# A change to a kernel

A Trainium2 kernel in Tile. Each change is traced through the code before it is run; then its result is given, and at the end why.

## The inputs

From the reference program:

~~~python
D_MODEL = 1024
BATCH = 1
SEQ = 256
DEPTH = 1
CHUNK = 64
CONV_K = 4
GDN_HEADS = D_MODEL // 128
GDN_DK = 128
GDN_DV = 128
GDN_QK = GDN_HEADS * GDN_DK
GDN_V = GDN_HEADS * GDN_DV
GDN_CONV_CH = 2 * GDN_QK + GDN_V
SSD_P = 64
SSD_HEADS = D_MODEL // SSD_P
SSD_G = 2
SSD_N = 128
SSD_INNER = SSD_HEADS * SSD_P
SSD_BC = SSD_G * SSD_N
SSD_CONV_CH = SSD_INNER + 2 * SSD_BC
MIX_WIDTH = GDN_V + SSD_INNER
IN_WIDTH = GDN_CONV_CH + GDN_V + 2 * GDN_HEADS + SSD_INNER + SSD_CONV_CH + SSD_HEADS
N_EXPERTS = 32
TOP_K = 4
D_FF = D_MODEL
SWIGLU_ALPHA = 1.702
SWIGLU_LIMIT = 7.0
EXPERT_BLOCK = 128
EPS = 1e-6
_first_inputs = first_inputs
_narrow_inputs = first_inputs
NSA_HEADS = 8
NSA_KV_GROUPS = 2
NSA_HEADS_PER_GROUP = NSA_HEADS // NSA_KV_GROUPS
NSA_HEAD_DIM = 64
CMP_BLOCK = 32
CMP_STRIDE = 16
CMP_RATIO = CMP_BLOCK // CMP_STRIDE
CMP_HIDDEN = 256
SLC_BLOCK = 64
SLC_TOPK = 16
WINDOW = 512
Q_BLOCK = 128
GLA_HEADS = 4
GLA_KEY_DIM = 64
GLA_VAL_DIM = 128
GLA_RANK = 16
def setup_inputs(seed=0):
    out = dict(first_inputs(seed))
    for name, value in second_inputs(seed + 1).items():
        if name != "x":
            out[name + "_2"] = value
    return out
def setup_inputs(seed=0):
    import zlib
    import numpy as np
    out = dict(_drawn_inputs(seed))
    spreads = {}
    factors = {'ssd_d': 8.0,
     'g_mix_2': 8.0,
     'cmp_pos_k_2': 38.218,
     'cmp_w1_k_2': 4.803,
     'cmp_b1_k_2': 64.0,
     'cmp_w2_k_2': 4.559,
     'cmp_b2_k_2': 64.0,
     'cmp_pos_v_2': 33.275,
     'cmp_b1_v_2': 33.64,
     'cmp_b2_v_2': 33.611,
     'gla_b_a_2': 8.0,
     'gla_norm_g_2': 8.0,
     'g_ffn_2': 5.455,
     'b_grp_2': 64.0,
     'b_exp_2': 24.296,
     'g_final_2': 8.287}
    for name, (base, spread) in spreads.items():
        noise = np.random.default_rng([zlib.crc32(name.encode()), seed]).standard_normal(out[name].shape)
        drawn = base * np.exp(spread * noise) if base else spread * noise
        out[name] = jnp.asarray(drawn.astype(out[name].dtype))
    for name, factor in factors.items():
        out[name] = (out[name] * factor).astype(out[name].dtype)
    return out
~~~

## The kernel

This version passes the check below. Parts that the changes do not touch are left out, as marked.

~~~python
import math
from contextlib import ExitStack
from collections import deque
import numpy as np
import concourse.bass as bass
import concourse.tile as tile
from concourse import mybir
from concourse.bass import ds
from concourse._compat import with_exitstack
F32 = mybir.dt.float32
F32R = mybir.dt.float32r
I32 = mybir.dt.int32
# ... lines 13 to 17 left out
P = 128
T = 256
D = 1024
KD = 8
NEG = -1e30
EPS = 1e-6
# ... lines 24 to 32 left out
    same = (row // 64) == (col // 64)
# ... lines 34 to 58 left out
def _pack(blocks):
    off, cols, o = {}, [], 0
# ... lines 61 to 93 left out
CA_OFF, CA = _pack(_consts_a())
CB_OFF, CB = _pack(_consts_b())
CM_OFF, CM = _pack(_masks())
W_CHUNK = 2048
class Stream:
    def __init__(self, nc):
        self.nc = nc
        self.todo, self.live, self.free = deque(), deque(), deque()
        self.held = deque()
# ... lines 103 to 114 left out
        if slot[0] in self.out:
# ... lines 116 to 121 left out
    def add(self, phase, src, shape, parts=None, split=False):
        self.todo.append((phase, src, shape, parts, split))
    def fill(self):
        while self.todo and len(self.live) < self.cap:
            phase, src, shape, parts, split = self.todo[0]
            slot = next((f for f in self.free if phase in f[1]), None)
            if slot is None:
                return
            self.free.remove(slot)
            self.todo.popleft()
            t = slot[0].tile([P, W_CHUNK], F32, tag="w", bufs=slot[1][phase], name="w")
            n = 1
            for d in shape:
                n *= d
            v = t[:, :n]
            if len(shape) == 2:
                v = v.rearrange("p (a b) -> p a b", a=shape[0])
            for i, ps in parts or [(slice(None), src)]:
                self.nc.sync.dma_start(v[i], ps)
            self.live.append((t[:, :n] if split else v, slot, split))
    def get(self, split=False):
        self.fill()
        if not split:
            v, slot = self._next(False)
            self.held.append(slot)
# ... lines 147 to 152 stand in the diff
    def _next(self, split):
        for i, (v, slot, sp) in enumerate(self.live):
            if sp == split:
                del self.live[i]
                return v, slot
        return None
    def _split(self):
        t = self._next(True)
        if t is None:
            return None
        v = self.splitter(t[0])
        self.give(t[1])
        return v
    def take(self):
        return self.held.pop()
    def give(self, slot):
        self._free(slot)
        self.fill()
    def done(self, n=1):
        for _ in range(n):
            self._free(self.held.popleft())
        self.fill()
# ... lines 175 to 179 left out
    def tile(self, shape, dt, tag=None, name=None, **kw):
        tag = tag or name
        return self.pools[tag not in self.left].tile(list(shape), dt, tag=tag, name=name or tag, **kw)
# ... lines 183 to 186 left out
def run_all(*gens):
    for _ in turns(*gens):
        pass
def turns(*gens):
    gens = list(gens)
    while gens:
        for g in list(gens):
            if next(g, gens) is gens:
                gens.remove(g)
        yield
def chain(*gens):
    for g in gens:
        yield from g
def weave(main, *sides):
    due = [0.0] * len(sides)
    for _ in main:
        for i, (g, rate) in enumerate(sides):
            due[i] += rate
            while due[i] >= 1:
                due[i] -= 1
                next(g, None)
def kernel_body(ctx, tc, ins, consts, out):
    nc = tc.nc
    k = K()
    pc = ctx.enter_context(tc.tile_pool(name="pc", bufs=1))
    pw = ctx.enter_context(tc.tile_pool(name="pw", bufs=N1))
    ps_cm = tc.tile_pool(name="psA", bufs=1, space=PSUM, reuse_waits="tile")
    cur = {"ps": ps_cm.__enter__(), "g": 5}
    ws = Stream(nc)
    def mm(o, l, r, start=True, stop=True):
        return nc.tensor.matmul(o, l, r, start=start, stop=stop)
    def warm(n, ins, src):
        with tc.issue_after(ins.ins):
            pt = bank()
            for _ in range(n):
                mm(pt, C("ident"), src)
    def tt(o, a, b, op=ALU.mult, eng=None):
        (eng or nc.vector).tensor_tensor(o, a, b, op=op)
    def act(o, i, f, **kw):
        nc.scalar.activation(o, i, f, **kw)
    def bank(tag="g", bufs=None, shape=(P, 512), dt=F32):
        return cur["ps"].tile(list(shape), dt, tag=tag, bufs=bufs or cur["g"], name=f"ps_{tag}")
    SP = nc.sync
    c0 = pc.tile([P, C0.shape[1]], F32, name="c0")
    SP.dma_start(c0, consts["c0"])
    def C(n):
        if n in C0_OFF:
            o, w = C0_OFF[n]
            return c0[:, o:o + w]
        o, w = CA_OFF[n]
        return ca[:, o:o + w]
    def Cb(n, m=P):
        return C(n).to_broadcast([P, m])
    ident = C("ident")
    x = pc.tile([P, 2, D], F32, name="x")
    mcol = pc.tile([P, 32], F32, name="mcol")
# ... lines 243 to 258 left out
    def colv(n):
        o, w = offs[n]
        return col_a[:, o:o + w]
# ... lines 262 to 265 left out
    ada_b, w_in = ins["ada_b"], ins["w_in"]
    pA = Sides(tc, "pA", {"a4", "wh", "wl", "vT", "cf", "gb0", "gh", "ssx", "jkx", "ss", "rsv", "rsq", "rs"})
# ... lines 268 to 272 left out
    def split_into(src, hi, lo, eng=None, scale=None):
        if scale is None:
            act(hi, src, AF.Copy)
            tt(lo, src, hi.bitcast(F32), ALU.subtract, eng=eng)
        else:
            act(hi, src, AF.Copy, scale=scale)
            nc.vector.scalar_tensor_tensor(lo, src, scale, hi.bitcast(F32), op0=ALU.mult, op1=ALU.subtract)
# ... lines 280 to 289 left out
    ws.splitter = splitter(pA)
    k.spd = SPD[0]
    def mm3(o, l, r, start=True, stop=True):
        mm(o, l[0], r[0], start=start, stop=False)
        mm(o, l[0], r[1], start=False, stop=False)
        mm(o, l[1], r[0], start=False, stop=stop)
    def rstd(dst, ss, scale, pool, tag, eps=(EPS,)):
        n = ss.shape[1]
        V = nc.vector
        v = pool.tile([P, n], F32, tag=tag + "v", name="rs_v")
        m = n // len(eps)
        for i, e in enumerate(eps):
            V.tensor_scalar(v[:, i * m:i * m + m], ss[:, i * m:i * m + m], scale, e, op0=ALU.mult, op1=ALU.add)
        q = pool.tile([P, n], F32, tag=tag + "q", name="rs_q")
        V.tensor_scalar(q.bitcast(I32), v.bitcast(I32), 1, None, op0=ALU.logical_shift_right)
        V.tensor_scalar(dst.bitcast(I32), q.bitcast(I32), -1, 0x5F3759DF, op0=ALU.mult, op1=ALU.add)
        V.tensor_scalar(v, v, -0.5, None, op0=ALU.mult)
        for _ in range(3):
            if n <= 2:
                for i in range(n):
                    c = slice(i, i + 1)
                    V.scalar_tensor_tensor(q[:, c], dst[:, c], v[:, c], dst[:, c], op0=ALU.mult, op1=ALU.mult)
            else:
                tt(q, dst, dst)
                tt(q, q, v)
            V.scalar_tensor_tensor(dst, q, 1.5, dst, op0=ALU.add, op1=ALU.mult)
# ... lines 316 to 324 left out
        for kk in range(KD):
# ... lines 326 to 337 left out
    gb = [pA.tile([P, D], F32, name="gb0"), pc.tile([P, D], F32, name="gb1")]
    cb = pA.tile([P, KD, 32], F32, name="cb")
    nc.vector.tensor_copy(cb, cact[:, :, None].to_broadcast([P, KD, 32]))
    def ada_first():
        pm = bank()
        for kk in range(KD):
            w = ws.get()
            for j in range(4):
                i = mm(pm[32 * j:32 * j + 32], cb[:, kk], w[:, j * 512:(j + 1) * 512], start=(kk == 0), stop=(kk == KD - 1))
            ws.done()
            if WARM[kk]:
                warm(WARM[kk], i, x[:, 0, 0:512])
            yield
        mr = pA.tile([P, 512], F32, tag="t2b", bufs=2, name="mr")
        act(mr, pm, AF.Copy)
        pt = bank()
        for q in range(4):
            i = nc.tensor.transpose(pt[:, q * P:(q + 1) * P], mr[:, q * P:(q + 1) * P], ident)
        if WARM[8]:
            warm(WARM[8], i, x[:, 0, 0:512])
        v = lambda a: a.rearrange("p (j q) -> p q j", j=4)
        tt(v(mcol[:, 0:16]), pt.rearrange("p (q j r) -> p q j r", q=4, r=32)[:, :, :, 0], v(colv("ada_b0")), ALU.add)
    def ada_batch(b):
        c0 = (1024, 0)[b - 1]
# ... lines 362 to 367 stand in the diff
                yield
            w = ws.get()
            if acc is None:
                acc = w
                slot = ws.take()
                nc.vector.tensor_scalar(acc, w, cact[:, 0:1], None, op0=ALU.mult)
            else:
                nc.vector.scalar_tensor_tensor(acc, w, cact[:, kk:kk + 1], acc, op0=ALU.mult, op1=ALU.add)
                ws.done()
            yield
        pt = bank()
        for j in range(8):
            mm(pt[:, j:j + 1], acc[:, c0 + j * P:c0 + j * P + P], C("ones"))
        tt(mcol[:, 8 + 8 * b:16 + 8 * b], pt[:, :8], colv("ada_b1")[:, 8 * b - 8:8 * b], ALU.add)
        for n in range(2):
            pg = bank()
# ... lines 384 to 389 stand in the diff
    rs1 = row_rms(x, "n1", pA)
    xn = [pA.tile([P, D], F32, tag="a4", bufs=NA4, name="xn") for _ in range(2)]
    for t in range(2):
        nc.vector.tensor_scalar(xn[t], x[:, t], rs1[:, t:t + 1], None, op0=ALU.mult)
    h32 = [pA.tile([P, 4, T], F32, tag="a4", bufs=NA4, name="h32") for _ in range(2)]
    for k2 in range(4):
        pt = bank()
        for i in range(2):
            for t in range(2):
                nc.tensor.transpose(pt[:, (i * 2 + t) * P:(i * 2 + t + 1) * P], xn[t][:, (k2 * 2 + i) * P:(k2 * 2 + i + 1) * P], ident)
        act(h32[k2 // 2][:, (k2 % 2) * 2:(k2 % 2) * 2 + 2].rearrange("p a b -> p (a b)"), pt, AF.Copy)
    run_all(a0)
    turn = vectors(pA, 45, (("norm2_g", 8, None), ("gdn_norm_g", 1, None), ("ssd_norm_g", 8, None), ("ssd_conv_b", 12, None),
                     ("ada_b1", 16, ada_b[0:1, 3072:5120])))
    ca = pc.tile([P, CA.shape[1]], F32, name="ca")
    SP.dma_start(ca, consts["ca"])
    col_w = pA.tile([P, 144], F32, name="col_w")
    sw1 = pA.tile([96, P], F32, tag="t2a", bufs=2, name="sw1")
    SP.dma_start(sw1, ins["gdn_conv_w"].rearrange("o j (r q) -> (o j r) q", q=P))
    sw2 = pA.tile([48, P], F32, tag="t2a", bufs=2, name="sw2")
# ... lines 410 to 412 left out
    SP.dma_start(wsm[:, :, 16:32], w_in[0, :, 6672:6688].rearrange("(k p) n -> p k n", p=P))
    rw = pc.tile([P, KD, 32], F32, name="rw")
    SP.dma_start(rw, ins["router_w"][0].rearrange("(k p) n -> p k n", p=P))
    rb = pc.tile([P, 32], F32, name="rb")
    SP.dma_start(rb, ins["router_b"][0:1, :].to_broadcast([P, 32]))
    rowsA = pA.tile([P, 64], F32, name="rowsA")
    ro = {}
    o = 0
    for n, cnt in (("gdn_a_log", 8), ("ssd_a_log", 16), ("gdn_dt_bias", 8), ("ssd_dt_bias", 16), ("ssd_d", 16)):
        SP.dma_start(rowsA[:, o:o + cnt], ins[n][0:1, :].to_broadcast([P, cnt]))
        ro[n] = rowsA[:, o:o + cnt]
        o += cnt
    a1 = pA.tile([P, KD], F32, name="a1")
    nc.vector.scalar_tensor_tensor(a1, mcol[:, 8:16], 1.0, colv("norm1_g"), op0=ALU.add, op1=ALU.mult)
    hT = [pA.tile([P, KD, T], F32R, name=f"hT{i}") for i in range(2)]
    for kk in range(KD):
        h = h32[kk // 4][:, kk % 4]
        nc.vector.tensor_scalar(h, h, a1[:, kk:kk + 1], mcol[:, kk:kk + 1], op0=ALU.mult, op1=ALU.add)
        split_into(h, hT[0][:, kk], hT[1][:, kk], eng=nc.gpsimd if kk % 2 else None)
    turn()
# ... lines 433 to 441 stand in the diff
    lg = pc.tile([P, 2, 32], F32, name="lg")
    lg36 = pc.tile([P, 2, 36], F32, name="lg36")
    gcp = pc.tile([P, KD], F32, name="gcp")
# ... lines 445 to 458 left out
    pC = Sides(tc, "pC", {"wh", "wl", "a4", "k1", "ss", "r12", "rsv", "rsq", "ssx", "jkx", "al", "gate", "rw36", "rb36", "ssg", "rsg", "rsgv", "rsgq"})
# ... lines 460 to 473 left out
    ps_cm.__exit__(None, None, None)
def mixer1(k):
    nc, tc, ws, pA = k.nc, k.tc, k.ws, k.pA
# ... lines 477 to 483 stand in the diff
    def a4r(name):
        return pA.tile([P, 1024], F32R, tag="a4", bufs=NA4, name=name)
    pb = bank()
    for kk in range(KD):
        mm(pb[:32, :T], k.wsm[:, kk], h32[kk // 4][:, kk % 4], start=(kk == 0), stop=(kk == KD - 1))
    smT = pA.tile([32, T], F32, name="smT")
    V.tensor_copy(smT, pb[:32, :T])
    pb = bank()
    for t in range(2):
        nc.tensor.transpose(pb[:, t * 32:(t + 1) * 32], smT[:, t * P:(t + 1) * P], ident[:32, :32])
    sp = pA.tile([P, 2, 32], F32, name="sp")
    b3 = pb[:, :64].rearrange("p (t n) -> p t n", t=2)
    nb = lambda n, w: ro[n][:, None, :].to_broadcast([P, 2, w])
# ... lines 497 to 529 left out
    def conv_silu(pj, wc, ct, nct, dst, bias=None):
        y = pA.tile([P, T], F32, tag="cv_y", bufs=2, name="cv_y")
        w = lambda j: wc[:, j * nct + ct:j * nct + ct + 1]
        if bias is None:
            act(y, pj, AF.Copy, scale=w(3))
        else:
# ... lines 536 to 544 stand in the diff
            pj = bank("pj", PJ)
            for ct in range(2):
                for kk in range(KD):
                    sl = slice(kk * 256 + ct * P, kk * 256 + ct * P + P)
                    mm3(pj[:, ct * T:(ct + 1) * T], (w[0][:, sl], w[1][:, sl]), (hT[0][:, kk], hT[1][:, kk]), start=(kk == 0), stop=(kk == KD - 1))
                if ct == 0:
                    yield
            if emit:
                for ct in range(2):
                    emit(2 * i + ct, pj[:, ct * T:(ct + 1) * T])
            else:
                emit2(i, pj)
            yield
    def proj_tok(n, l, emit):
        for i in range(n):
            w = ws.get(split=True)
            pj = bank("pj", PJ)
            for t in range(2):
                for kk in range(KD):
                    sl = slice(kk * 256, kk * 256 + 256)
                    mm3(pj[:, t * 256:(t + 1) * 256], (l(0, kk, t), l(1, kk, t)), (w[0][:, sl], w[1][:, sl]), start=(kk == 0), stop=(kk == KD - 1))
# ... lines 566 to 576 stand in the diff
    bc = a4("bc").rearrange("p (c s) -> p c s", c=4)
    xs = [a4(f"xs{t}") for t in range(2)]
# ... lines 579 to 591 stand in the diff
        xdt = [a4(f"xdt{t}") for t in range(2)]
        for t in range(2):
            tt(h3(xdt[t]), h3(xs[t]), dt[:, t, :, None].to_broadcast([P, 16, 64]))
            tt(h3(xs[t]), h3(xs[t]), ro["ssd_d"][:, :, None].to_broadcast([P, 16, 64]), eng=nc.gpsimd)
        xw = a4("xw")
        tt(h3(xw), h3(xdt[0]), es4[:, 1, 0, :, None].to_broadcast([P, 16, 64]), eng=nc.gpsimd)
        yield
        st = a4("st")
        for g in range(2):
            pt = bank()
            nc.tensor.transpose(pt[:, :P], bc[:, g, 0:P], ident)
# ... lines 603 to 606 left out
            act(st[:, g * 512:(g + 1) * 512], pS, AF.Copy)
        pcb = bank()
        for g in range(2):
            for t in range(2):
                mm(pcb[:, (g * 2 + t) * P:(g * 2 + t + 1) * P], bc[:, g, t * P:(t + 1) * P], bc[:, 2 + g, t * P:(t + 1) * P])
# ... lines 612 to 617 left out
        pt = bank()
# ... lines 619 to 622 left out
        for g in range(2):
            m = [a4("m") for _ in range(2)]
            for q in range(4):
                pg = bank()
                for i in range(2):
                    h = g * 8 + q * 2 + i
                    mm(pg[:, i * T:(i + 1) * T], e16[:, h:h + 1].to_broadcast([48, P]), hl)
                    for t in range(2):
                        c0 = (q * 2 + i) * P
# ... lines 632 to 652 left out
                    yo = pA.tile([P, 512], F32, tag="t2b", bufs=2, name="yo")
# ... lines 654 to 661 left out
    def emit_kq(a):
        def f(h, pj):
            dst = qkv(h)[:, a].rearrange("p n s -> p (n s)")
# ... lines 665 to 673 left out
    k.spd = SPD[1]
# ... lines 675 to 677 left out
    k.spd = SPD[2]
# ... lines 679 to 687 left out
    def gdn_prep():
        ls = pA.tile([P, 2, 16], F32, name="ls")
        act(ls, ssq, AF.Ln, bias=C("eps"))
# ... lines 691 to 708 left out
        for d, c, ng, row in ((dS, cS, "negS64", rB), (dT, rB, "negT64", rC)):
            for hh in range(2):
                sl = slice(hh * 512, hh * 512 + 512)
                tt(v4(d[:, sl]), hcol(c)[:, 4 * hh:4 * hh + 4], C(ng)[:, None, None, :].to_broadcast([P, 4, 2, 64]), ALU.add)
                pg = bank()
# ... lines 714 to 744 left out
        def nblk(r, m, off=False):
            c0 = m * 64 + (0 if off else (r % 2) * 32)
# ... lines 747 to 779 left out
        for r in range(4):
            c0 = (r % 2) * 32
            tt(v3(Y)[R4[r], :, c0:c0 + 32], v3(Yc, 32)[R4[r]], b32[R4[r]], eng=nc.gpsimd)
        p1 = bank()
        for c in range(2):
# ... lines 785 to 788 left out
            act(Qc[a], p1[a], AF.Copy)
# ... lines 790 to 797 left out
        yield
    def catp(nm):
        return [[a4r(f"{nm}{i}{p}").rearrange("p (c s) -> p c s", c=4) for p in range(2)] for i in range(2)]
    cats = []
# ... lines 802 to 808 stand in the diff
                if i % 2 == 1:
                    g = i // 2
                    jk = pA.tile([P, 512], F32, tag="t2b", bufs=2, name="jk2")
# ... lines 812 to 822 stand in the diff
        for c in range(8):
            pt = bank()
            for t in range(2):
                nc.tensor.transpose(pt[:, t * P:(t + 1) * P], ys[t][:, c * P:(c + 1) * P], ident)
            cf = pA.tile([P, T], F32, tag="cf", bufs=2, name="cf")
            act(cf, pt[:, :T], AF.Copy, scale=colv("ssd_norm_g")[:, c:c + 1])
            split_into(cf, cats[c // 4][0][:, c % 4], cats[c // 4][1][:, c % 4])
            if c % 2:
                yield
# ... lines 832 to 838 stand in the diff
    vt = []
    def emit_v(h, pj):
        if not vt:
            vt.extend(a4(f"vt{t}") for t in range(2))
        vT = pA.tile([P, T], F32, tag="vT", bufs=2, name="vT")
        conv_silu(pj, cwg, 16 + h, 24, vT)
        pt = bank()
# ... lines 846 to 857 stand in the diff
        sl = slice(t * 8 + hg * 4, t * 8 + hg * 4 + 4)
        for h in range(4 * hg, 4 * hg + 4):
            jk = pA.tile([P, P], F32, tag="jk", bufs=1, name="jk")
            act(jk, o[t][:, h * P:(h + 1) * P], AF.Square, accum_out=sso[:, t * 8 + h:t * 8 + h + 1])
        k.rstd(rso[:, sl], sso[:, sl], 1.0 / 128, pA, "rso")
# ... lines 863 to 868 stand in the diff
            Rx = slice(64 - 64 * c, 128 - 64 * c)
            ms = lambda h: slice((h % 4) * P, (h % 4 + 1) * P)
            HG = [range(0, 4), range(4, 8)]
            HS = [slice(0, 512), slice(512, 1024)]
            rr, oo, vv = [], [], []
            for hg in range(2):
                if n == 0:
                    rr.append(vt[t][:, HS[hg]])
                    continue
                pk, pq = bank(), bank()
                for h in HG[hg]:
                    mm(pk[R, ms(h)], qkv(h)[:, 0, n], S[:, h * P:(h + 1) * P])
                    mm(pq[Rx, ms(h)], qkv(h)[:, 1, n], S[:, h * P:(h + 1) * P])
                r = pA.tile([P, 512], F32, tag="t2a", bufs=2, name="r")
                oq = pA.tile([P, 512], F32, tag="oq", bufs=2, name="oq")
                for h in HG[hg]:
                    V.scalar_tensor_tensor(r[R, ms(h)], pk[R, ms(h)], eA[R, t, h:h + 1], vt[t][R, h * P:(h + 1) * P], op0=ALU.mult, op1=ALU.subtract)
                for h in HG[hg]:
                    act(oq[Rx, ms(h)], pq[Rx, ms(h)], AF.Copy, scale=eC[Rx, t, h:h + 1])
                rr.append(r)
                oo.append(oq)
                yield
            for hg in range(2):
# ... lines 892 to 894 left out
                vn = pA.tile([P, 512], F32, tag="t2b", bufs=2, name="vn")
                act(vn[R], pv[R], AF.Copy, scale=1.0 if n == 0 else -1.0)
                vv.append(vn)
                yield
            for hg in range(2):
                vn = vv[hg]
                if n < 3:
                    pS = bank()
                    for h in HG[hg]:
                        mm(pS[:, ms(h)], kd[t][R, h * P:(h + 1) * P], vn[R, ms(h)])
                    for h in HG[hg]:
                        Sh = S[:, h * P:(h + 1) * P]
# ... lines 907 to 911 left out
                for h in HG[hg]:
                    mm(po[Rx, ms(h)], qkT[R, (h * 2 + t) * 64:(h * 2 + t + 1) * 64], vn[R, ms(h)])
                if n > 0:
                    tt(o[t][Rx, HS[hg]], oo[hg][Rx], po[Rx], ALU.add)
                else:
# ... lines 917 to 969 stand in the diff
            yield m
            if (j + 1) * 2 // every > i and i < len(side):
                yield side[i]
                i += 1
        yield from side[i:]
    a0 = ada_batch(0)
# ... lines 976 to 984 stand in the diff
    gu, dn = ins["moe_w_gu"], ins["moe_w_down"]
    for p in range(17):
        if p < 16:
# ... lines 988 to 995 left out
        elif p > 0:
            for k2 in range(4):
                for e in (2 * p - 2, 2 * p - 1):
# ... lines 999 to 1023 stand in the diff
        k.rstd(k.rs2, ss, 1.0 / D, pool, "rs")
        for t in range(2):
            nc.vector.scalar_tensor_tensor(dst[:, t], pl[t][:, :n], k.rs2[:, t:t + 1], bias, op0=ALU.mult, op1=ALU.add)
    return emit, logits
def slots_of(k, pool, sel, pos):
    pp = k.bank()
    k.mm(pp[:, 0:64], k.C("strict"), sel.rearrange("p t e -> p (t e)"), stop=False)
    i = k.mm(pp[:, 32:64], k.Cb("ones"), sel[:, 0], start=False)
    if WARM2[1]:
        k.warm(WARM2[1], i, k.ca[:, 0:512])
# ... lines 1034 to 1036 left out
def rounds_of(k, pool, sel, S):
    V = k.nc.vector
    E = P // S
# ... lines 1040 to 1057 left out
class Moe:
# ... lines 1059 to 1073 left out
        self.bias = None
        self.tick = lambda: None
    def select(self, ne, pos, base=None):
        k, pool, nc, S = self.k, self.pool, self.k.nc, self.S
# ... lines 1078 to 1081 left out
        pb = pos[:, :, :, None].to_broadcast(sh)
# ... lines 1083 to 1088 left out
    def weigh(self, ne, sel, Gw):
        k, pool, nc, S = self.k, self.pool, self.k.nc, self.S
# ... lines 1091 to 1094 left out
        pt = k.bank()
# ... lines 1096 to 1107 left out
    def gather(self, xe, rs, c0, n):
        k = self.k
        c = slice(c0, c0 + n)
        for d in range(KD):
            if n == P or d % 2 == 0:
                pg = k.bank()
# ... lines 1114 to 1129 left out
    def gate_up(self, xe, x0, w, oh, pre=None):
        k, S = self.k, self.S
        nj = 2 * self.F // 512
        gu = [k.bank("gu", 4) for _ in range(nj)]
        ready = 0
# ... lines 1135 to 1151 left out
    def transposes(self, a):
# ... lines 1153 to 1155 left out
        for h in range(nf // 4):
# ... lines 1157 to 1160 left out
            dst = aT[:, h * 4:h * 4 + 4].rearrange("p f s -> p (f s)")
# ... lines 1162 to 1166 left out
    def down(self, aT, w):
        k, S = self.k, self.S
# ... lines 1169 to 1186 left out
    def down_last(self, aT, w, sgT, after):
        k, S = self.k, self.S
# ... lines 1189 to 1211 left out
    def run(self, w, hook, after=lambda n: None):
# ... lines 1213 to 1244 left out
    def rest(self, cnt, w):
        k, nc, tc, pool, S, E, ng = self.k, self.k.nc, self.k.tc, self.pool, self.S, self.E, self.ng
# ... lines 1247 to 1266 left out
class Ring1:
    def __init__(self, ws):
        self.ws = ws
# ... lines 1270 to 1280 left out
    def dn(self, f, n, e):
        c0 = f % 2 * 1024 + n * 512
# ... lines 1283 to 1322 left out
        k, V, pool = m.k, m.k.nc.vector, m.pool
# ... lines 1324 to 1333 left out
def block1_moe(k, pool):
    nc, ins, ws, mm, tt, act, C = k.nc, k.ins, k.ws, k.mm, k.tt, k.act, k.C
    V, x = nc.vector, k.x
    lg = k.lg
    t8 = pool.tile([P, 2, 8], F32, name="t8")
    nm = pool.tile([P, 2], F32, name="nm")
    mr = pool.tile([P, 2, 32], F32, name="mr")
# ... lines 1341 to 1354 left out
    V.tensor_reduce(gs, G, axis=AX.X, op=ALU.add)
# ... lines 1356 to 1365 left out
        tt(bgu[r], bsrc[r], bgu[r].bitcast(F32), ALU.subtract, eng=nc.gpsimd)
    m = Moe(k, pool, False, k.a2, k.mcol[:, 16:24], pos, Gw, k.gb[1], 1024, 64)
    m.bias = bgu
# ... lines 1369 to 1402 left out
    def cols(w, c0, n):
        for c in range(c0, c0 + n, 256):
            ws.add("C", w[:, c:c + 256].rearrange("(k p) n -> p k n", p=P), (8, 256), split=True)
# ... lines 1406 to 1419 left out
    nc, ins, tt, act, C = k.nc, k.ins, k.tt, k.act, k.C
    V, Q = nc.vector, nc.sync
    c = k.c2 = K()
    cb = p2.tile([P, CB.shape[1]], F32, name="cb")
# ... lines 1424 to 1461 left out
    c.rw = p2.tile([P, KD, 36], F32, name="rw36")
# ... lines 1463 to 1466 left out
    c.rb = p2.tile([P, 36], F32, name="rb36")
# ... lines 1468 to 1483 left out
    for _ in range(8):
# ... lines 1485 to 1502 left out
    V.tensor_scalar(kq, kq, 12582912.0, None, op0=ALU.add)
    V.tensor_scalar(kq, kq, 12582912.0, None, op0=ALU.subtract)
# ... lines 1505 to 1516 left out
    act(c.cos, ang, AF.Sin, scale=-1.0, bias=C("halfpi"))
# ... lines 1518 to 1520 left out
def mixer2(k, pool):
    nc, ins, ws, mm, mm3, tt, act, bank, C = k.nc, k.ins, k.ws, k.mm, k.mm3, k.tt, k.act, k.bank, k.C
    Cb, split_into, tc = k.Cb, k.split_into, k.tc
    V, x, ident = nc.vector, k.x, k.ident
# ... lines 1525 to 1528 left out
    ws.splitter = k.splitter(pool)
    k.spd = SPD[5]
    rw, rb = tl([P, KD, 36], name="rw36"), tl([P, 36], name="rb36")
# ... lines 1532 to 1538 left out
        sl = slice(n * 512, n * 512 + 512)
# ... lines 1540 to 1547 left out
    V.tensor_reduce(ss, s12, axis=AX.X, op=ALU.add)
# ... lines 1549 to 1557 left out
    for kk in range(KD):
        pt = bank()
# ... lines 1560 to 1564 left out
    def proj_ch(n, emit, nk=KD, rhs=None):
        rhs = rhs or uT
        per = 8 // nk
        for i in range(n):
            w = ws.get(split=True)
            for b in range(per):
                pj = bank("pj", PJ)
                for ct in range(2):
                    for kk in range(nk):
                        c0 = kk * 256 * per + (b * 2 + ct) * P
                        sl = slice(c0, c0 + P)
                        mm3(pj[:, ct * T:(ct + 1) * T], (w[0][:, sl], w[1][:, sl]), (rhs(0, kk), rhs(1, kk)), start=(kk == 0), stop=(kk == nk - 1))
                    if ct == 0 and per == 1:
                        yield
                emit(i * per + b, pj)
                yield
    def proj_tok(n, emit, l=None):
        l = l or (lambda part, kk, t: uT(part, kk)[:, t * P:(t + 1) * P])
        for i in range(n):
            w = ws.get(split=True)
            pj = bank("pj", PJ)
            for t in range(2):
                for kk in range(KD):
                    sl = slice(kk * 256, kk * 256 + 256)
                    mm3(pj[:, t * 256:(t + 1) * 256], (l(0, kk, t), l(1, kk, t)), (w[0][:, sl], w[1][:, sl]), start=(kk == 0), stop=(kk == KD - 1))
                if t == 1:
                    emit(i, pj)
                yield
    pa = bank()
    for kk in range(KD):
# ... lines 1595 to 1599 left out
    pt = bank()
# ... lines 1601 to 1607 left out
        pl = bank()
# ... lines 1609 to 1622 left out
    def rope(dst, src, ti, sc=None):
# ... lines 1624 to 1645 left out
        pt = bank()
# ... lines 1647 to 1700 left out
        hs = tl([P, 256], "k1", 6, "hs")
# ... lines 1702 to 1712 left out
        V.tensor_scalar(hu, hu, 0.044715, 1.0, op0=ALU.mult, op1=ALU.add)
        tt(hu, hu, hx)
        act(hu, hu, AF.Tanh, scale=math.sqrt(2 / math.pi))
        V.tensor_scalar(hu, hu, 0.5, 0.5, op0=ALU.mult, op1=ALU.add)
# ... lines 1717 to 1729 left out
        pt = bank()
# ... lines 1731 to 1738 left out
    def attention():
        onT.extend(tl([P, 4, T], "a4", NC4, "onT", dt=F32R) for _ in range(2))
        for t in range(2):
# ... lines 1742 to 1748 left out
            bc = lambda a, n=8: B(a)[:, t * 15:(t + 1) * 15][:, None, :].to_broadcast([P, n, 15])
# ... lines 1750 to 1772 left out
            for b in range(2):
                sm = tl([P, 8], "sm", 2)
                pTs = {}
                for h0 in range(0, 8, per):
# ... lines 1777 to 1799 left out
                    for kt in range(nt):
                        dst = pT[kt][:, h0 % 4:h0 % 4 + per].rearrange("p h q -> p (h q)")
# ... lines 1802 to 1823 left out
    def gla():
        at = [tl([P, 4, P], "at", 3) for _ in range(2)]
# ... lines 1826 to 1828 left out
        for m in (128, 64, 32, 16, 8, 4, 2, 1, 0):
# ... lines 1830 to 1849 left out
            for t in ([2] if m == 128 else [0, 1]):
                sc, qc = (slice(0, P), slice(P, T)) if t == 2 else (slice(t * P, (t + 1) * P),) * 2
                for j in range(2):
                    for r in range(2):
                        R = slice(64 * r, 64 * r + 64)
                        c0 = ((t % 2) * 2 + j) * P
# ... lines 1856 to 1882 left out
    th = []
# ... lines 1884 to 1887 left out
        act(a, pj, AF.Tanh, scale=0.5)
        V.scalar_tensor_tensor(a, a, 1.0, pj, op0=ALU.add, op1=ALU.mult)
    glT = []
    def gla_gate():
        glT.extend(tl([P, 4, T], "a4", NC4, "glT", dt=F32R) for _ in range(2))
        for c in range(4):
# ... lines 1894 to 1896 left out
            cf = tl([P, T], "k1", 6)
# ... lines 1898 to 1905 left out
        act(half(tm, i), pj, AF.Tanh, scale=0.5)
    side, side2 = chain(compress(), attention()), chain(gla(), gla_gate())
    k.spd = SPD[6]
# ... lines 1909 to 1915 left out
    k.spd = SPD[7]
    def emit_a(i, pj):
        d = half(tm, i)
        V.scalar_tensor_tensor(d, d, 1.0, pj, op0=ALU.add, op1=ALU.mult)
# ... lines 1920 to 1923 left out
        V.scalar_tensor_tensor(d, d, 1.0, pj, op0=ALU.add, op1=ALU.mult)
        tt(d, d, half(tm, i), ALU.add)
        split_into(d, half([a[0] for a in mx], i), half([a[1] for a in mx], i), scale=0.5)
    run_all(proj_ch(2, emit_a, nk=4, rhs=lambda part, kk: onT[part][:, kk]))
    run_all(proj_ch(2, emit_b, nk=4, rhs=lambda part, kk: glT[part][:, kk]))
    def add(t, sl, o):
        tt(x[:, t, sl], x[:, t, sl], o, ALU.add)
    emit, logits = router_logits(k, pool, add, lambda: tl([P, 256], "k1", 6, "xT"), rw, 36)
# ... lines 1932 to 1949 left out
class Ring2:
    def __init__(self, ws):
        self.ws = ws
# ... lines 1953 to 1963 left out
    def dn(self, f, n, e):
        c0 = f % 2 * 1024 + n * 512
# ... lines 1966 to 2006 left out
def block2_moe(k, pool):
    nc, ins, mm, tt, act, C = k.nc, k.ins, k.mm, k.tt, k.act, k.C
    V, x = nc.vector, k.x
    lg = k.lg36
# ... lines 2011 to 2014 left out
    mr = pool.tile([P, 2, 32], F32, name="mr")
    pg = pool.tile([P, 2, 8], F32, name="pg")
# ... lines 2017 to 2046 left out
    V.tensor_reduce(gs, G, axis=AX.X, op=ALU.add)
# ... lines 2048 to 2063 left out
        sl = slice(n * 512, (n + 1) * 512)
# ... lines 2065 to 2075 left out
        sl = slice(n * 512, (n + 1) * 512)
# ... lines 2077 to 2082 left out
def softplus(k, dst, src, pool, tags=("sp_e", "sp_u", "sp_z", "sp_d"), bufs=(1, 1, 1, 1)):
    nc, tt, act = k.nc, k.tt, k.act
    V = nc.vector
# ... lines 2086 to 2091 left out
    V.tensor_scalar(u, e, 1.0, None, op0=ALU.add)
    act(z, u, AF.Ln)
    d = pool.tile(sh, F32, tag=tags[3], bufs=bufs[3], name="sp_d")
    V.tensor_scalar(d, u, 1.0, None, op0=ALU.is_equal)
# ... lines 2096 to 2098 left out
    tt(z, z, u)
    tt(z, z, e)
    V.scalar_tensor_tensor(dst, src, 0.0, z, op0=ALU.max, op1=ALU.add)
NA4 = 17
# ... lines 2103 to 2111 stand in the diff
NC4 = 8
FILL3 = 1.1
FILL4 = 2.2
FILL5 = 1.6
# ... lines 2116 to 2118 left out
WARM2 = (0, 0)
# ... lines 2120 to 2126 left out
_INS = [
    "x", "c", "ada_w", "ada_b", "norm1_g", "norm2_g", "w_in", "gdn_conv_w", "gdn_a_log", "gdn_dt_bias",
    "gdn_norm_g", "ssd_conv_w", "ssd_conv_b", "ssd_a_log", "ssd_dt_bias", "ssd_d", "ssd_norm_g", "w_out",
# ... lines 2130 to 2154 left out
~~~

## The check

Each version is built for the chip and then run in the instruction-level simulator with its race detector on. The run must end, and the outputs must be finite and agree with the reference within bounds. A version can fail by a data race, a semaphore race, a deadlock, NaN or inf, wrong values, a read of memory that it has not written, or a refusal by the build. The simulator fills memory that was never written with NaN and refuses most reads of bytes that still belong to an earlier tile. Tile gives a tile its slot at its first write; tiles of one tag take their slots in the order in which the code first writes them, while other ready work may be reordered; a deadlock over slots is found when the kernel is built.

## Change 1, to the kernel above

~~~diff
--- before.py
+++ after.py
@@ -147,6 +147,9 @@
             return v
         v, self.ahead = self.ahead or self._split(), self._split()
         return v
+    def raw(self):
+        self.fill()
+        return self._next("mm")
     def ready(self):
         self.fill()
         return any(not sp for _, _, sp in self.live)
@@ -362,6 +365,11 @@
         g0 = 1024 - c0
         g = gb[b - 1]
         SP.dma_start(g, ada_b[0:1, 2048 * b + g0:2048 * b + g0 + 1024].to_broadcast([P, 1024]))
+        if b == 1:
+            yield from ada_sums(b, c0, g0, g)
+        else:
+            yield from ada_products(b, c0, g0, g)
+    def ada_sums(b, c0, g0, g):
         acc = None
         for kk in range(KD):
             while not ws.ready():
@@ -384,6 +392,30 @@
             mm(pg, Cb("ones"), acc[:, g0 + n * 512:g0 + n * 512 + 512])
             tt(g[:, n * 512:(n + 1) * 512], g[:, n * 512:(n + 1) * 512], pg, ALU.add)
         ws.give(slot)
+    def ada_products(b, c0, g0, g):
+        pm = None
+        for kk in range(KD):
+            while not ws.ready():
+                yield
+            w = ws.get()
+            pm = pm or bank()
+            for j in range(4):
+                mm(pm[32 * j:32 * j + 32], cb[:, kk], w[:, j * 512:(j + 1) * 512], start=(kk == 0), stop=(kk == KD - 1))
+            ws.done()
+            yield
+        mr = pA.tile([P, 512], F32, tag="mr", name="mr")
+        act(mr, pm, AF.Copy)
+        pt = bank()
+        for q in range(4):
+            nc.tensor.transpose(pt[:, q * P:(q + 1) * P], mr[:, q * P:(q + 1) * P], ident)
+        v = lambda a: a.rearrange("p (j q) -> p q j", j=2)
+        tt(v(mcol[:, 8 + 8 * b:16 + 8 * b]), pt.rearrange("p (q j r) -> p q j r", q=4, r=32)[:, :, c0 // 512:c0 // 512 + 2, 0],
+           v(colv("ada_b1")[:, 8 * b - 8:8 * b]), ALU.add)
+        for n in range(2):
+            r = 32 * (g0 // 512 + n)
+            pg = bank()
+            mm(pg, ident[:, r:r + 1].to_broadcast([P, P]), mr)
+            tt(g[:, n * 512:(n + 1) * 512], g[:, n * 512:(n + 1) * 512], pg, ALU.add)
     a0 = ada_first()
     for _ in range(NAD):
         next(a0)
@@ -433,9 +465,7 @@
     pb = bank()
     nc.tensor.transpose(pb[:, :96], sw1, ident[:96, :96])
     nc.tensor.transpose(pb[:, 96:144], sw2, ident[:48, :48])
-    nc.vector.tensor_scalar(col_w, pb[:, :144], 0.5, None, op0=ALU.mult)
-    hb = pA.tile([P, 12], F32, name="hb")
-    nc.vector.tensor_scalar(hb, colv("ssd_conv_b"), 0.5, None, op0=ALU.mult)
+    nc.vector.tensor_copy(col_w, pb[:, :144])
     a2 = pc.tile([P, KD], F32, name="a2")
     cr = pc.tile([P, 32], F32, name="cr")
     rs2 = pc.tile([P, 2], F32, name="rs2")
@@ -477,7 +507,7 @@
     mm, mm3, tt, act, bank, C, ident = k.mm, k.mm3, k.tt, k.act, k.bank, k.C, k.ident
     Cb = k.Cb
     split_into = k.split_into
-    hT, h32, ro, col_w, hb, colv = k.hT, k.h32, k.ro, k.col_w, k.hb, k.colv
+    hT, h32, ro, col_w, colv = k.hT, k.h32, k.ro, k.col_w, k.colv
     V = nc.vector
     def a4(name):
         return pA.tile([P, 1024], F32, tag="a4", bufs=NA4, name=name)
@@ -536,9 +566,7 @@
             act(y, pj, AF.Identity, scale=w(3), bias=bias)
         for s in (1, 2, 3):
             V.scalar_tensor_tensor(y[:, s:], pj[:, :T - s], w(3 - s), y[:, s:], op0=ALU.mult, op1=ALU.add)
-        th = pA.tile([P, T], F32, tag="cv_t", bufs=2, name="cv_t")
-        act(th, y, AF.Tanh)
-        V.scalar_tensor_tensor(dst, th, 1.0, y, op0=ALU.add, op1=ALU.mult)
+        act(dst, y, AF.Silu)
     def proj_ch(n, emit, emit2=None):
         for i in range(n):
             w = ws.get(split=True)
@@ -566,11 +594,6 @@
                 if t == 1:
                     emit(i, pj)
                 yield
-    def twice_silu(pj):
-        th = pA.tile([P, 512], F32, tag="t2a", bufs=2, name="hs")
-        act(th, pj, AF.Tanh, scale=0.5)
-        V.scalar_tensor_tensor(th, th, 1.0, pj, op0=ALU.add, op1=ALU.mult)
-        return th
     cwg = col_w[:, 0:96]
     cws = col_w[:, 96:144]
     h3 = lambda a: a.rearrange("p (h q) -> p h q", q=64)
@@ -579,13 +602,13 @@
     def emit(c, pj):
         if c < 8:
             xT = pA.tile([P, T], F32, tag="vT", bufs=2, name="xT")
-            conv_silu(pj, cws, c, 12, xT, bias=hb[:, c:c + 1])
+            conv_silu(pj, cws, c, 12, xT, bias=colv("ssd_conv_b")[:, c:c + 1])
             pt = bank()
             for t in range(2):
                 nc.tensor.transpose(pt[:, t * P:(t + 1) * P], xT[:, t * P:(t + 1) * P], ident)
                 act(xs[t][:, c * P:(c + 1) * P], pt[:, t * P:(t + 1) * P], AF.Copy)
         else:
-            conv_silu(pj, cws, c, 12, bc[:, c - 8], bias=hb[:, c:c + 1])
+            conv_silu(pj, cws, c, 12, bc[:, c - 8], bias=colv("ssd_conv_b")[:, c:c + 1])
     ada1 = k.ada_batch(1)
     weave(proj_ch(6, emit), (ada1, RA[0]))
     def ssd():
@@ -802,7 +825,8 @@
     ssy = pA.tile([P, 4], F32, name="ssy")
     def ssd_gate():
         def emit(i, pj):
-            g2 = twice_silu(pj)
+            g2 = pA.tile([P, 512], F32, tag="t2a", bufs=2, name="hs")
+            act(g2, pj, AF.Silu)
             for t in range(2):
                 y = ys[t][:, i * 256:(i + 1) * 256]
                 tt(y, y, g2[:, t * 256:(t + 1) * 256], eng=nc.gpsimd)
@@ -812,11 +836,11 @@
                     act(jk, ys[t][:, g * 512:(g + 1) * 512], AF.Square, accum_out=ssy[:, t * 2 + g:t * 2 + g + 1])
         yield from proj_tok(4, lambda part, kk, t: hT[part][:, kk, t * P:(t + 1) * P], emit)
         rsy = pA.tile([P, 4], F32, name="rsy")
-        k.rstd(rsy, ssy, 0.25 / 512, pA, "rsy")
+        k.rstd(rsy, ssy, 1.0 / 512, pA, "rsy")
         for t in range(2):
             for g in range(2):
                 y = ys[t][:, g * 512:(g + 1) * 512]
-                V.tensor_scalar(y, y, rsy[:, t * 2 + g:t * 2 + g + 1], 0.5, op0=ALU.mult, op1=ALU.mult)
+                V.tensor_scalar(y, y, rsy[:, t * 2 + g:t * 2 + g + 1], None, op0=ALU.mult)
         cats.extend(catp("cs"))
         yield
     def ssd_cat():
@@ -832,7 +856,7 @@
     x, gb = k.x, k.gb
     def out_part(i, pj):
         sl = slice(i * 256, (i + 1) * 256)
-        d = pA.tile([P, 2, 256], F32, tag="t2a", bufs=2, name="d")
+        d = pA.tile([P, 2, 256], F32, tag="zt", name="d")
         tt(d, pj.rearrange("p (t n) -> p t n", t=2), gb[0][:, None, sl].to_broadcast([P, 2, 256]))
         tt(x[:, :, sl], x[:, :, sl], d, ALU.add, eng=nc.gpsimd)
     ssd_out = proj_tok(4, lambda part, kk, t: cats[kk // 4][part][:, kk % 4, t * P:(t + 1) * P], out_part)
@@ -846,12 +870,7 @@
         for t in range(2):
             nc.tensor.transpose(pt[:, t * P:(t + 1) * P], vT[:, t * P:(t + 1) * P], ident)
             act(vt[t][:, h * P:(h + 1) * P], pt[:, t * P:(t + 1) * P], AF.Copy)
-    ada2 = k.ada_batch(2)
-    fill = chain(ssd_gate(), turns(proj_ch(4, emit_v), ssd_cat()))
-    weave(gdn_prep(), (fill, FILL1), (ada2, RA[2]))
-    run_all(fill)
-    S = a4("S")
-    o = [a4(f"o{t}") for t in range(2)]
+    o = []
     sso = pA.tile([P, 16], F32, name="sso")
     rso = pA.tile([P, 16], F32, name="rso")
     def gdn_norm(t, hg):
@@ -863,6 +882,8 @@
         o3 = o[t][:, hg * 512:(hg + 1) * 512].rearrange("p (h d) -> p h d", h=4)
         tt(o3, o3, rso[:, sl, None].to_broadcast([P, 4, P]))
     def gdn_steps():
+        S = a4("S")
+        o.extend(a4(f"o{t}") for t in range(2))
         for n in range(4):
             t, c = n // 2, n % 2
             R = slice(64 * c, 64 * c + 64)
@@ -917,53 +938,79 @@
                     V.tensor_copy(o[t][Rx, HS[hg]], po[Rx])
                 if c == 1:
                     gdn_norm(t, hg)
+                    done[0] = hg == 1
                 yield
     zs = []
     def emit_z(i, pj):
         if not zs:
             zs.extend(a4(f"zs{i}").rearrange("p (c s) -> p c s", c=4) for i in range(2))
-        g2 = pA.tile([P, 512], F32, tag="zt", bufs=1, name="zt")
-        act(g2, pj, AF.Tanh, scale=0.5)
-        V.scalar_tensor_tensor(zs[i // 2][:, (i % 2) * 2:(i % 2) * 2 + 2], g2.rearrange("p (a b) -> p a b", a=2), 1.0,
-                               pj.rearrange("p (a b) -> p a b", a=2), op0=ALU.add, op1=ALU.mult)
+        act(zs[i // 2][:, (i % 2) * 2:(i % 2) * 2 + 2], pj.rearrange("p (a b) -> p a b", a=2), AF.Silu)
     k.spd = SPD[3]
-    fill = chain(proj_ch(4, None, emit_z), ssd_out)
-    weave(gdn_steps(), (fill, FILL2), (ada2, RA[3]))
-    run_all(fill, ada2)
+    gh = colv("gdn_norm_g")
+    catg, held = [], []
+    def add(t, sl, o):
+        d = pA.tile([P, 256], F32, tag="vT", bufs=2, name="d")
+        tt(d, o, gb[0][:, sl])
+        tt(x[:, t, sl], x[:, t, sl], d, ALU.add)
+    def router():
+        V.scalar_tensor_tensor(k.a2, k.mcol[:, 24:32], 1.0, colv("norm2_g"), op0=ALU.add, op1=ALU.mult)
+        pt = bank()
+        for kk in range(KD):
+            mm(pt[:, :32], k.mcol[:, 16 + kk:17 + kk].to_broadcast([P, P]), k.rw[:, kk], start=(kk == 0), stop=(kk == KD - 1))
+        tt(k.cr, pt[:, :32], k.rb, ALU.add)
+        tt(k.rw, k.rw, k.a2[:, :, None].to_broadcast([P, KD, 32]))
+        return router_logits(k, pA, add, lambda: pA.tile([P, 256], F32, tag="cf", bufs=2, name="xT"), k.rw, 32)
+    def gdn_cat(t):
+        for hg in range(2):
+            pt = bank()
+            for i in range(4):
+                h = hg * 4 + i
+                nc.tensor.transpose(pt[:, i * P:(i + 1) * P], o[t][:, h * P:(h + 1) * P], C("swap"))
+            sl = slice(t * P, (t + 1) * P)
+            V.scalar_tensor_tensor(catg[hg][:, :, sl], pt.rearrange("p (c s) -> p c s", c=4), gh, zs[hg][:, :, sl], op0=ALU.mult, op1=ALU.mult)
+    def gdn_out(t, emit):
+        for i in range(4):
+            if t == 0:
+                c = ws.raw()
+                while c is None:
+                    yield
+                    c = ws.raw()
+                held.append(c)
+            w, slot = held[i]
+            pj = bank("pj", PJ)
+            for kk in range(KD):
+                mm(pj[:, :256], catg[kk // 4][:, kk % 4, t * P:(t + 1) * P], w[:, kk * 256:(kk + 1) * 256], start=(kk == 0), stop=(kk == KD - 1))
+            if t:
+                ws.give(slot)
+            emit(i, t, pj[:, :256])
+            yield
+    def first_tile():
+        yield from ada2
+        r.extend(router())
+        while not done[0]:
+            yield
+        catg.extend(a4(f"cg{i}").rearrange("p (c s) -> p c s", c=4) for i in range(2))
+        gdn_cat(0)
+        yield
+        yield from gdn_out(0, r[0].tile)
+    r, done = [], [False]
+    ada2 = k.ada_batch(2)
+    fill = chain(proj_ch(4, emit_v), ssd_gate(), turns(ssd_cat()), ssd_out, proj_ch(4, None, emit_z), first_tile())
+    weave(chain(gdn_prep(), gdn_steps()), (fill, FILL1), (ada2, RA[2]))
+    run_all(fill)
     pA.end(1)
     k.ring1_cm = tc.tile_pool(name="pr", bufs=1, reuse_waits="tile", side="right")
     k.ring1 = k.ring1_cm.__enter__()
     ws.ring(k.ring1, NR1, {"B": NR1})
-    k.spd = SPD[4]
-    V.scalar_tensor_tensor(k.a2, k.mcol[:, 24:32], 1.0, colv("norm2_g"), op0=ALU.add, op1=ALU.mult)
-    pt = bank()
-    for kk in range(KD):
-        mm(pt[:, :32], k.mcol[:, 16 + kk:17 + kk].to_broadcast([P, P]), k.rw[:, kk], start=(kk == 0), stop=(kk == KD - 1))
-    tt(k.cr, pt[:, :32], k.rb, ALU.add)
-    tt(k.rw, k.rw, k.a2[:, :, None].to_broadcast([P, KD, 32]))
-    gh = pA.tile([P, 1], F32, name="gh")
-    V.tensor_scalar(gh, colv("gdn_norm_g"), 0.5, None, op0=ALU.mult)
-    catg = catp("cg")
-    for h in range(8):
-        pt = bank()
-        for t in range(2):
-            nc.tensor.transpose(pt[:, t * P:(t + 1) * P], o[t][:, h * P:(h + 1) * P], C("swap"))
-        cf = pA.tile([P, T], F32, tag="cf", bufs=2, name="cf")
-        V.scalar_tensor_tensor(cf, pt[:, :T], gh, zs[h // 4][:, h % 4], op0=ALU.mult, op1=ALU.mult)
-        split_into(cf, catg[h // 4][0][:, h % 4], catg[h // 4][1][:, h % 4])
-    def add(t, sl, o):
-        d = pA.tile([P, 256], F32, tag="vT", bufs=2, name="d")
-        tt(d, o, gb[0][:, sl])
-        tt(x[:, t, sl], x[:, t, sl], d, ALU.add)
-    emit, logits = router_logits(k, pA, add, lambda: pA.tile([P, 256], F32, tag="cf", bufs=2, name="xT"), k.rw, 32)
-    run_all(proj_tok(4, lambda part, kk, t: catg[kk // 4][part][:, kk % 4, t * P:(t + 1) * P], emit))
-    logits(k.lg, k.cr)
+    gdn_cat(1)
+    run_all(gdn_out(1, r[0].tile))
+    r[1](k.lg, k.cr)
 def mixer1_chunks(ws, ins):
     ada, w_in, w_out = ins["ada_w"][0], ins["w_in"][0], ins["w_out"][0]
     def ada_batch(b):
         return [(ada[kk * P:(kk + 1) * P, b * 2048:(b + 1) * 2048], (2048,), None, False) for kk in range(KD)]
-    def cols(w, c0, n):
-        return [(w[:, c:c + 256].rearrange("(k p) n -> p k n", p=P), (8, 256), None, True) for c in range(c0, c0 + n, 256)]
+    def cols(w, c0, n, kind=True):
+        return [(w[:, c:c + 256].rearrange("(k p) n -> p k n", p=P), (8, 256), None, kind) for c in range(c0, c0 + n, 256)]
     def mixed(main, side, every):
         i = 0
         for j, m in enumerate(main):
@@ -976,9 +1023,9 @@
     xbc = cols(w_in, 5136, 1536)
     order = a0[:NA0] + xbc[:1] + a0[NA0:]
     order += mixed(xbc[1:] + cols(w_in, 1024, 1024) + cols(w_in, 0, 1024), ada_batch(1), 3)
-    order += mixed(cols(w_in, 4112, 1024) + cols(w_in, 2048, 1024) + cols(w_in, 3072, 1024) + cols(w_out[1024:2048], 0, 1024),
+    order += mixed(cols(w_in, 2048, 1024) + cols(w_in, 4112, 1024) + cols(w_out[1024:2048], 0, 1024) + cols(w_in, 3072, 1024),
                    ada_batch(2), 4)
-    order += cols(w_out[0:1024], 0, 1024)
+    order += cols(w_out[0:1024], 0, 1024, "mm")
     for o in order:
         ws.add("A", *o)
 def moe1_chunks(ws, ins):
@@ -999,25 +1046,30 @@
                     ws.add("B", dn[0, e, k2 * 256:(k2 + 1) * 256, :].rearrange("(p k) n -> p (k n)", k=2), (2048,))
 def router_logits(k, pool, add, tile, rw, n):
     x, nc = k.x, k.nc
-    pl = [k.bank() for _ in range(2)]
+    pl = {}
     ssx = pool.tile([P, 2, 4], F32, name="ssx")
+    def emit_t(i, t, o):
+        sl = slice(i * 256, (i + 1) * 256)
+        add(t, sl, o)
+        if t not in pl:
+            pl[t] = k.bank()
+        pt = k.bank()
+        for j in range(2):
+            nc.tensor.transpose(pt[:, j * P:(j + 1) * P], x[:, t, i * 256 + j * P:i * 256 + j * P + P], k.ident)
+        xT = tile()
+        if t:
+            k.act(xT, pt[:, :256], AF.Copy)
+        else:
+            nc.vector.tensor_copy(xT, pt[:, :256])
+        for j in range(2):
+            mi = k.mm(pl[t][:, :n], xT[:, j * P:(j + 1) * P], rw[:, i * 2 + j], start=(i == 0 and j == 0), stop=(i == 3 and j == 1))
+        k.act(tile(), x[:, t, sl], AF.Square, accum_out=ssx[:, t, i:i + 1])
+        if i == 3 and t and WARM2[0]:
+            k.warm(WARM2[0], mi, k.ca[:, 0:512])
     def emit(i, pj):
-        sl = slice(i * 256, (i + 1) * 256)
         for t in range(2):
-            add(t, sl, pj[:, t * 256:(t + 1) * 256])
-            pt = k.bank()
-            for j in range(2):
-                nc.tensor.transpose(pt[:, j * P:(j + 1) * P], x[:, t, i * 256 + j * P:i * 256 + j * P + P], k.ident)
-            xT = tile()
-            if t:
-                k.act(xT, pt[:, :256], AF.Copy)
-            else:
-                nc.vector.tensor_copy(xT, pt[:, :256])
-            for j in range(2):
-                mi = k.mm(pl[t][:, :n], xT[:, j * P:(j + 1) * P], rw[:, i * 2 + j], start=(i == 0 and j == 0), stop=(i == 3 and j == 1))
-            k.act(tile(), x[:, t, sl], AF.Square, accum_out=ssx[:, t, i:i + 1])
-        if i == 3 and WARM2[0]:
-            k.warm(WARM2[0], mi, k.ca[:, 0:512])
+            emit_t(i, t, pj[:, t * 256:(t + 1) * 256])
+    emit.tile = emit_t
     def logits(dst, bias):
         ss = pool.tile([P, 2], F32, name="ss")
         nc.vector.tensor_reduce(ss, ssx, axis=AX.X, op=ALU.add)
@@ -2103,9 +2155,8 @@
 PJ = 3
 NSPL = 4
 SPD = ((1, 2),) * 3 + ((1, 2, 3), (1, 3), (), (1, 2), (1, 2))
-RA = (0.34, 0.4, 0.25, 0.3)
-FILL1 = 0.8
-FILL2 = 0.6
+RA = (0.34, 0.4, 0.3)
+FILL1 = 0.88
 N1 = 4
 N2 = 11
 N4 = 14
~~~

### Trace

1. Hunks in order.
- `Stream.raw`: takes chunks marked "mm"; pool `pw`, tag "w".
- `ada_batch`: b=1 goes to `ada_sums`, b=2 to the new `ada_products` (PSUM tag "g" tiles `pm`, `pt`, `pg`; SBUF tag "mr"; `mcol[:, 24:32]`, `gb[1]`).
- `col_w` is no longer halved; `hb` is removed.
- `conv_silu`, `ssd_gate`, `emit_z`: the Tanh form becomes `AF.Silu`; rstd scale 0.25/512 becomes 1/512; tag "cv_t" is dropped.
- `out_part`: `d` moves to tag "zt".
- `S` and `o` (tag "a4") are made inside `gdn_steps`; new flag `done[0]`.
- New `router`, `gdn_cat`, `gdn_out`, `first_tile`; one weave over `gdn_prep` and `gdn_steps`.
- Chunk order: v, SSD gate, `w_out[1024:2048]`, z; the last four chunks are "mm".
- `router_logits`: `pl[t]` made on first use; per-tile `emit_t`.
- `RA`, `FILL1`.

2. Silu arithmetic. Old conv: y is half the true value and (tanh(y)+1)·y equals silu(2y). New: full weights and bias, then Silu, which the Trainium skill, ScalarE: Activation LUTs, lists as a function. Gate: the old result was 2·y·silu, with scale 0.25/512 and a factor 0.5; the new one uses 1/512 and no factor, the same value. For z, 0.5·g times 2·silu becomes g times silu. All three agree.

3. Chunk order against consumers. `fill` takes `proj_ch(4, emit_v)`, `ssd_gate`, `ssd_out`, `proj_ch(4, None, emit_z)`. The order list gives columns 2048, 4112, `w_out[1024:2048]`, 3072, the same sequence. In `mixed(…, 4)`, (j+1)·2//4 > i places an ada chunk after j = 1, 3, … 15, eight in all. The chunks arrive as: v0 v1 a0 v2 v3 a1 g0 g1 a2 g2 g3 a3 w0 w1 a4 w2 w3 a5 z0 z1 a6 z2 z3 a7, then four "mm".

4. The "mm" kind. `if split else v` is true for "mm", so `w` is flat [P, 2048], and `w[:, kk*256:(kk+1)*256]` is k-block kk. `"mm" == True` is false, so `_split` skips these chunks; `not sp` is false, so `ready()` ignores them. `first_tile` drains `ada2` before `ws.raw()`, so up to four slots are free for the four held chunks (`N1 = 4`); the ring setup and `cap` are left out. At t=1 each slot goes back by `ws.give(slot)` after its matmuls.

5. `ada_products` values, b=2: c0=0, g0=1024. `pm[32j:32j+32]` holds output columns j·512 onward, and each j is its own quadrant, so `start=(kk == 0)` clears only that group's bits. After the transposes, pt[p, q, j, 0] is column j·512+q·128+p. The slice j = 0:2 goes to `mcol` index j·4+q, the column blocks that `ada_sums` wrote. The row select uses r = 64 and 96, columns 1024 to 2047, as g0 requires. The values match.

6. Lifetime of `pm`. It is first written at kk=0 and read only at `act(mr, pm, AF.Copy)` after kk=7. Chunk a7 sits behind z3, so one of the five "g" slots (`"g": 5`) is held through `gdn_prep`, `ssd_cat` and `ssd_out`, and into `gdn_steps`. Four slots remain. Does any section need five live at once? In `gdn_steps`, `pk, pq` are read in their own step; `pv` is read by `act(vn[R], pv[R], …)` at once; `pS` and `po` make two. The fill banks `pt` in `emit_v` and `ssd_cat` are consumed within a step. The bank lines of `gdn_prep` are mostly left out. The printed lines need at most two or three live.

7. Late overlap on "g". `yield from ada2` finishes `pm` before `router()` runs, so `pm` and `pl[0]` are never both live. `pl[0]` then lives until `logits`, with `pl[1]` and `pt` beside it after the weave: three of five, closed by the order in `first_tile`.

8. Does `gdn_steps` start before `vt` exists? `weave` advances main first, then `fill` by 0.88 per step. `proj_ch(4, emit_v)` yields twice per chunk, and heads 0-1, 2-3, 4-5, 6-7 are written at fill steps 2, 4, 6, 8. Step 8 needs 0.88·m ≥ 8, so m = 10 main yields. The first GDN step reads `vt[t][:, HS[0]]` (heads 0-3, fill step 4, m = 5) and the second reads heads 4-7, so `gdn_prep` must yield about nine times. Its yields lie mainly in omitted lines, so the count is not given.

9. `done[0]` and `gdn_cat(0)`. The flag is set under `c == 1`: False at n=1, hg=0; True at n=1, hg=1, after `gdn_norm(0, 1)`; False at n=3, hg=0; True at the end. If `first_tile` polls between these, `o[0]` is complete; otherwise it spins until the final True or passes in `run_all(fill)`. The rows `Rx` are 64:128 at c=0 and 0:64 at c=1, so all of `o[0]` is written first. `zs` is finished earlier in the chain. `gdn_cat(1)` follows the whole weave.

10. `gdn_cat` and `gdn_out` operands. `pt` is [P, 4, 128], `gh` is a per-partition column, and `zs[hg][:, :, sl]` is [P, 4, 128]: one PSUM input and one SBUF input. The matmul has fp32 `catg` [128, 128] and fp32 `w` [128, 256], with output 256 columns. At t=0 it reads only the columns 0:128 that `gdn_cat(0)` wrote.

11. Residual order and `rw`. `ssd_out` adds into `x` before `first_tile` starts, so the `Square` and the transposes in `emit_t` see the finished sum. `router()` reads `mcol[:, 16:32]` after both batches, and scales `k.rw` before the first `emit_t` reads it.

12. `pA.end(1)` now falls between `first_tile` and the t=1 work. The tags that cross it are "a4", "vT", "cf", "gb0", "ssx", "ss", "rsv" and "rsq", all in the left set. "mr" and "zt" are finished before that line. Tag "zt" now has one user; bufs comes from the pool.

13. Tag "a4", 17 slots. During the weave these can be live: `ys` (2), `vt` (2), `cats` (4), `S`, `o` (2) and GDN work tiles; later `zs` (2) and `catg` (2) after `cats` is read out. `cats` is written at about fill steps 18-21 and freed at step 29, possibly while `gdn_prep` or `gdn_steps` tiles are live. How many "a4" tiles `gdn_prep` holds is in omitted lines; the printed ones total 11 at the peak.

14. Shared small tags. "t2a" (`r`, two live across yields) and `hs` can interleave: `hs` written while both `r` tiles are live waits only for reads of `r` by the `pv` matmuls, which do not depend on `hs`. A cycle could close only if `ssd_gate` (fill steps 9-17) overlaps n ≥ 1 of `gdn_steps`, which needs a short `gdn_prep`. `d` in `ssd_out`, which likely does overlap, now uses "zt" and avoids this. "t2b" (`jk2`, `vn`) has the same dependence on timing.

15. Weighing. No printed line yields a fault certain on every schedule; values, operands and write-before-read orders close. The open risks are a slot deadlock on "g", "a4", "t2a" or "t2b", then an early read of `vt`, all resting on omitted counts. The riskiest new access is the long-held `pm`, closed by `yield from ada2` ahead of `router()` and by four slots left for short-lived banks. The forecast is a pass.

Verdict before the run: it passes the check (chance of passing: 62 in 100).

### Result

The version passed the check. It also gave the right result on a Trainium2 chip.

## Why change 1 passed

A near version deadlocked:

~~~text
DeadlockException: Deadlock detected!
Tile mr_3767 (needed by I-3768, InstActivation from kernel.py::229) is waiting for a slot of tag 't2b' of pool 'pAr' (bufs=2); all of that tag's slots are held by vn_3694, vn_3738.
Tile w_4380 (needed by I-4381, InstDMACopy from kernel.py::140) is waiting for a slot of tag 'w' (without tag= or offset=, a tile's tag is its name) of pool 'pw' (bufs=4); all of that tag's slots are held by w_3640, w_3706, w_3830, w_3951.
If the tiles on a line above must be live at the same time, raise bufs= for their tag or give some of them another tag.
  line 2202, in kernel: with _tile.TileContext(nc) as tc, ExitStack() as ctx:
~~~

From that version to this one:

~~~diff
--- before.py
+++ after.py
@@ -404,5 +404,5 @@
             ws.done()
             yield
-        mr = pA.tile([P, 512], F32, tag="t2b", bufs=2, name="mr")
+        mr = pA.tile([P, 512], F32, tag="mr", name="mr")
         act(mr, pm, AF.Copy)
         pt = bank()
@@ -857,5 +857,5 @@
     def out_part(i, pj):
         sl = slice(i * 256, (i + 1) * 256)
-        d = pA.tile([P, 2, 256], F32, tag="t2a", bufs=2, name="d")
+        d = pA.tile([P, 2, 256], F32, tag="zt", name="d")
         tt(d, pj.rearrange("p (t n) -> p t n", t=2), gb[0][:, None, sl].to_broadcast([P, 2, 256]))
         tt(x[:, :, sl], x[:, :, sl], d, ALU.add, eng=nc.gpsimd)
~~~

The fragile place is the small two-slot tags that the woven `ada2`, `fill` and `gdn_steps` write. In `gdn_steps`, `for hg in range(2)` writes two `vn` tiles, tag "t2b", `bufs=2`, with a yield after each; their readers, the `pS` and `po` matmuls, are written only in the next loop. The weave can run the tail of `ada_products` in that gap. In the near version `mr` had `tag="t2b", bufs=2`, and the message shows `mr_3767` waiting while `vn_3694, vn_3738` hold both slots. `mr` needs a `vn` read, but when it lands in that gap, the `pt` that its transposes write first stands before `pS` in the code; both have tag "g", and tiles of one tag are first written in code order, so `pS` waits behind `mr`. The message does not name this pair. The wait of `w_4380` is likely downstream: four chunks whose readers are stuck.

The rule comes from the message: tiles live together need more bufs or another tag. `tag="mr"` gives `mr` its own slot. The `mr` of `ada_first` keeps "t2b" safely, since `run_all(a0)` finishes before any `vn` exists. Moving `d` to "zt" keeps it away from the two `r` tiles; the message names no "t2a" wait, and that edit alone was not run.

The trace in hindsight. The trace saw the right class of risk but closed the wrong place: step 15 named `pm` as riskiest and never tested why `mr` has its own tag, the line the near run blames. Step 14 came closest, with the two-live-across-yields argument for "t2a" and "t2b". Step 13 is false in "the printed ones total 11 at the peak": the tiles it lists, `ys` 2, `vt` 2, `cats` 4, `S` 1, `o` 2, give 11, but `ys` is last read in `ssd_cat`, before the code writes `S` and `o`, so they give 9 at the peak; the full count rested on left-out lines, as did steps 4, 6 and 8. Its "freed at step 29" is one step early: `turns` yields once more after `ssd_cat` ends, so `ssd_out` takes fill steps 23 to 30. The pass settles the slot doubts on "g", "a4", "t2a", "t2b" and the early `vt` read.

To carry over. When a change weaves a generator into a loop that holds all bufs of a tag across a yield (two `vn` on "t2b"), check the tag of every tile the woven code writes; it must not be that tag if the holders' readers are written later and wait behind that tile, by data or by the code order of tiles of one tag.
